# A change to a kernel

A Trainium2 kernel in raw Bass. Each change is traced through the code before it is run; then its result is given, and at the end why.

## The inputs

From the reference program:

~~~python
D_MODEL = 1024
BATCH = 1
SEQ = 512
DEPTH = 1
ATTN_HEADS = 8
ATTN_HEAD_DIM = 64
ATTN_WIDTH = ATTN_HEADS * ATTN_HEAD_DIM
IDX_HEADS = 8
IDX_DIM = 64
TOPK_MAX = 256
Q_BLOCK = 128
REL_BUCKETS = 32
REL_MAX_DISTANCE = 128
RWKV_HEADS = 8
RWKV_HEAD_DIM = 64
RWKV_WIDTH = RWKV_HEADS * RWKV_HEAD_DIM
DECAY_LORA = 64
AAA_LORA = 64
GATE_LORA = 160
FFN_HIDDEN = ((8 * D_MODEL + 3 * 256 - 1) // (3 * 256)) * 256
RMS_EPS = 1e-6
GN_EPS = 64e-5
ATTN_SPLITS = (ATTN_WIDTH, ATTN_WIDTH, ATTN_WIDTH, IDX_HEADS * IDX_DIM, IDX_DIM, IDX_HEADS)
RWKV_SPLITS = (RWKV_WIDTH, RWKV_WIDTH, RWKV_WIDTH, DECAY_LORA, AAA_LORA, GATE_LORA)
ATTN_IN = sum(ATTN_SPLITS)
RWKV_IN = sum(RWKV_SPLITS)
GATE_IN = 2 * D_MODEL
IN_WIDTH = ATTN_IN + RWKV_IN + GATE_IN
_first_inputs = first_inputs
_narrow_inputs = first_inputs
CHUNK = 64
D_RNN = 1280
RNN_HEADS = 20
RNN_HEAD_DIM = D_RNN // RNN_HEADS
CONV_WIDTH = 4
LRU_C = 8.0
D_SGU = 1024
SGU_GROUPS = 8
SGU_BLOCK = 128
N_BRANCH = 2
def setup_inputs(seed=0):
    out = dict(first_inputs(seed))
    for name, value in second_inputs(seed + 1).items():
        if name != "x":
            out[name + "_2"] = value
    for name, value in third_inputs(seed + 2).items():
        if name != "x":
            out[name + "_3"] = value
    return out
def setup_inputs(seed=0):
    import zlib
    import numpy as np
    out = dict(_drawn_inputs(seed))
    spreads = {}
    factors = {'norm_mix_g_2': 2.677,
     'lru_lambda_2': 82.104,
     'a_log_3': 2.977,
     'g_norm_mlp_3': 2.869,
     'conv_w_2': 26.448,
     'conv_b_2': 55.36,
     'lru_w_a_2': 29.344,
     'lru_b_a_2': 64.0,
     'lru_w_x_2': 25.672,
     'lru_b_x_2': 64.0,
     'w_branch_a_2': 8.0}
    for name, (base, spread) in spreads.items():
        noise = np.random.default_rng([zlib.crc32(name.encode()), seed]).standard_normal(out[name].shape)
        drawn = base * np.exp(spread * noise) if base else spread * noise
        out[name] = __import__('jax').numpy.asarray(drawn.astype(out[name].dtype))
    for name, factor in factors.items():
        out[name] = (out[name] * factor).astype(out[name].dtype)
    return out
~~~

## The kernel

This version passes the check below. Parts that the changes do not touch are left out, as marked.

~~~python
from contextlib import ExitStack
import numpy as np
import concourse.bass as bass
from concourse import mybir
F32 = mybir.dt.float32
F32R = mybir.dt.float32r
ALU = mybir.AluOpType
ACT = mybir.ActivationFunctionType
P = 128
T = 512
NT = T // P
D = 1024
DC = D // P
HD = 64
RING = 4
# ... lines 16 to 23 left out
LN2 = float(np.log(2.0))
# ... lines 25 to 27 left out
PARTS2 = [8, 8, 8, 8]
HIDDEN = 8
# ... lines 30 to 36 stand in the diff
VEC = {}
_at = 0
# ... lines 39 to 56 left out
def constants():
# ... lines 58 to 73 left out
        at = CST["level"][0] + n * P
# ... lines 75 to 77 left out
    sel = np.zeros((P, 4, P))
# ... lines 79 to 91 left out
        self.made, self.seen = {}, {}
    def up(self, sem):
        self.made[sem.name] = self.made.get(sem.name, 0) + 1
        return 1
    def own(self, sem):
        return self.made[sem.name]
    def next(self, sem, k=1):
        self.seen[sem.name] = self.seen.get(sem.name, 0) + k
        return self.seen[sem.name]
def program(nc, a, out):
    ctx = ExitStack()
    with ctx:
# ... lines 104 to 108 left out
        xh = ctx.enter_context(nc.sbuf_tensor("xh", [P, DC, T], F32R))
# ... lines 110 to 112 left out
        slab_high = ctx.enter_context(nc.sbuf_tensor("slab_high", [P, RING, SLAB * P], F32R))
# ... lines 114 to 118 left out
        work = ctx.enter_context(nc.sbuf_tensor("work", [P, NW * T], F32))
        work_r = [nc.alloc_sbuf_tensor_at(f"work_r{g}", [P, min(GROUP, NW - g * GROUP) * T], F32R,
                                          offset=work_at + g * GROUP * T * 4) for g in range(-(-NW // GROUP))]
        bank = [ctx.enter_context(nc.psum_tensor(f"bank{i}", [P, T], F32)) for i in range(8)]
        sems = {}
        def S(name):
            if name not in sems:
                sems[name] = ctx.enter_context(nc.semaphore(name))
            return sems[name]
        psum_for = {"act": S("psum_for_act"), "dve": S("psum_for_dve"),
                    "act_beside": S("beside_for_act"), "dve_beside": S("beside_for_dve")}
# ... lines 130 to 132 left out
        def W(i, n=1):
            if i >= NW:
                g, k = divmod(i - NW, DC)
                return (x_raw if g else xh_plain)[:, k:k + n, :].rearrange("p c t -> p (c t)")
            return work[:, i * T:(i + n) * T]
        def W3(i, n):
            return W(i, n).rearrange("p (c t) -> p c t", c=n)
# ... lines 140 to 147 left out
        def C(name, i=0, n=None):
            at, w = CST[name]
            return cst[:, at + i:at + i + (n or w)]
        def V(name, i=0):
            at = VEC[name][0] + i
            return vec[:, at:at + 1]
        def SM(i, n=1):
            return small[:, i:i + n]
# ... lines 156 to 159 left out
        ident = C("ident")
        ones = C("ones")
        pair = C("pair")
        def feed_forward(up, n_up, down, parts):
# ... lines 164 to 177 stand in the diff
        merge_slabs = MERGE_SLABS
# ... lines 179 to 193 left out
        entries = {
# ... lines 195 to 199 left out
            "up3_0": (0, "ffn3", list(range(26, 34)), list(range(40, 48)), (48, 49, 50)),
# ... lines 201 to 214 stand in the diff
        block = ctx.enter_context(nc.Block())
        @block.tensor
        def _(pe):
# ... lines 218 to 222 left out
            def hand(b, who):
                handed[who] += 1
                last[b] = (evac_by[who], handed[who])
                return 1
            def mark(stage):
                handed_at[stage] = dict(handed)
# ... lines 229 to 235 left out
            def dense(stage, n_slabs, kc, moving, whos, ready):
                handed_at[stage] = dict(handed)
                who_of = [whos[p % len(whos)] for p in range(RING)]
                each = {w: who_of.count(w) for w in ("act", "dve")}
                rank = [who_of[:p].count(who_of[p]) for p in range(RING)]
                base, hand0 = slabs[0], dict(handed)
                def some(i, count, first):
                    for j in range(count):
                        slot = (base + j) % RING
                        pe.wait_ge(S("slab_split"), i * RING + (base + j + 1))
                        if first:
                            if last[j]:
                                pe.wait_ge(*last[j])
                        else:
                            pe.wait_ge(evac_by[who_of[j]], hand0[who_of[j]] + rank[j] + 1 +
                                       each[who_of[j]] * (i - 1))
                        for k in range(kc):
                            if first and j == 0 and ready is not None:
                                pe.wait_ge(ready, n.next(ready))
                            at = slice(k * P, (k + 1) * P)
                            one, ins = product(j, (slab_high[:, slot, at], slab_low[:, slot, at]), moving(k),
                                               k == 0, k == kc - 1)
                            if k == 0:
                                one.then_inc(begun, 1)
                        ins.then_inc(psum_for[who_of[j]], 1)
                whole, rest = divmod(n_slabs, RING)
                some(0, RING, True)
                if whole > 1:
                    with pe.Fori(1, whole) as i:
                        some(i, RING, False)
                if rest:
                    some(whole, rest, False)
                slabs[0] += n_slabs
                for g in range(n_slabs):
                    w = who_of[g % RING]
                    handed[w] += 1
                    last[g % RING] = (evac_by[w], handed[w])
            early = [0]
            early_blocks = [None]
            def early_gates(products):
                for _ in range(products):
                    t, k = divmod(early[0], DC)
                    b = t % 4
                    if k == 0:
                        slot = slabs[0] % RING
                        slabs[0] += 1
                        pe.wait_ge(S("slab_split"), slabs[0])
                        if last[b]:
                            pe.wait_ge(*last[b])
                        early_blocks[0] = slot
                    slot, at = early_blocks[0], slice(k * P, (k + 1) * P)
                    one, ins = product(b, (slab_high[:, slot, at], slab_low[:, slot, at]), (xh[:, k, :], xl[:, k, :]),
                                       k == 0, k == DC - 1)
                    if k == 0:
                        one.then_inc(begun, 1)
                    if k == DC - 1:
                        ins.then_inc(S("gate_done"), 1)
                        last[b] = (S("gate_out"), t + 1)
                    early[0] += 1
            def merge(name, nb, high, low, n_tiles):
                layout = merge_slabs[name]
                mark(name)
                for j in range(DC):
                    at, left, c = -1, 0, 0
                    for g, width in enumerate(n_tiles):
# ... lines 301 to 303 left out
                        for k in range(width):
# ... lines 305 to 314 left out
                            one, ins = product(b, (slab_high[:, slot, col], slab_low[:, slot, col]),
# ... lines 316 to 329 left out
            def turn(parts, b, who, row=0):
                if last[b]:
                    pe.wait_ge(*last[b])
                for in_, at in parts:
                    m, f = in_.shape[0], in_.shape[-1]
                    ins = pe.transpose(bank[b][0:f, at:at + m], in_, ident[row:row + m, row:row + m])
                ins.then_inc(psum_for[who], hand(b, who))
                return last[b]
            def norm(stage):
                sum_tiles([W(entries[stage][4][0])], 4, "act", ones, S("squares_ready"))
            def entry(stage):
                high, low = entries[stage][2:4]
                mark(f"{stage}_entry")
                for j in range(RING):
# ... lines 344 to 348 left out
                    for k in range(DC):
# ... lines 350 to 352 left out
                        one, ins = product(j, (slab_high[:, slot, at], slab_low[:, slot, at]),
# ... lines 354 to 436 left out
            xnk = lambda k: (xh[:, k, :], xl[:, k, :])
# ... lines 438 to 535 left out
            def masked_products(ch, heads):
                cs = slice(ch * P, (ch + 1) * P)
# ... lines 538 to 547 left out
            def turn_operands(ch):
                cs = slice(ch * P, (ch + 1) * P)
# ... lines 550 to 569 left out
            def inverse_times(ch):
# ... lines 571 to 575 left out
                for h in range(8):
                    hs = slice(h * HD, (h + 1) * HD)
# ... lines 578 to 676 left out
            early_gates(32 * DC - early[0])
            merge("w_merge2", 2, 29, 11, [RC, 8])
# ... lines 679 to 684 stand in the diff
            for t in range(NT):
                turn([(W(8 + c)[:, t * P:(t + 1) * P], c * P) for c in range(4)], 4 + t % 2, "act")
            pe.wait_ge(S("decay_row"), n.next(S("decay_row")))
            for h in range(4):
                sel = C("sel", h * P, P)
# ... lines 690 to 716 left out
                pe.matmul(bank[7][:, :], ones, W(44), start=True, stop=True).then_inc(psum_for["act"], hand(7, "act"))
# ... lines 718 to 736 left out
            def squares_sum(h):
                pe.wait_ge(S("h_square"), n.next(S("h_square")))
                if last[7]:
# ... lines 740 to 745 stand in the diff
                b = 4 + i % 2
# ... lines 747 to 749 left out
                early_gates(IN_GLA + (half < 2))
# ... lines 751 to 774 left out
                if h and half == 32:
# ... lines 776 to 808 stand in the diff
                    b = 6 + m % 2
                    if last[b]:
                        pe.wait_ge(*last[b])
# ... lines 812 to 817 stand in the diff
                whole_inverse(merge_levels(26, 28, lambda lv: 38 + lv % 2,
                                           lambda h, c0=c0: mats[0:HD, h % 4, c0 + h // 4, 0, HD:P], begun_at,
                                           lambda lv: early_gates(IN_LEVEL)), True)
            pe.wait_ge(*tokens)
            for ch in range(NT):
                cs = slice(ch * P, (ch + 1) * P)
                hs = [slice(h * P, (h + 1) * P) for h in range(4)]
                if ch:
# ... lines 826 to 828 left out
                    for h in range(4):
                        ins = pe.matmul(bank[4][:, hs[h]], W(8 + h)[:, cs], W(41)[:, hs[h]], start=True, stop=True)
                    ins.then_inc(psum_for["dve"], hand(4, "dve"))
                    pe.wait_ge(*last[4])
                if last[5]:
                    pe.wait_ge(*last[5])
                for h in range(4):
                    ins = pe.matmul(bank[5][:, hs[h]], W(22 + ch)[:, hs[h]], (W(39) if ch else W(34 + ch))[:, hs[h]],
                                    start=True, stop=True)
                ins.then_inc(psum_for["act"], hand(5, "act"))
                early_gates(IN_STATE)
                pe.wait_ge(*last[5])
                if last[6]:
                    pe.wait_ge(*last[6])
                for h in range(4):
                    if ch:
                        pe.matmul(bank[6][:, hs[h]], W(41)[:, hs[h]], W(30 + h)[:, cs], start=True, stop=False)
# ... lines 846 to 911 left out
        def _(act):
# ... lines 913 to 941 left out
            early = [0, 0]
# ... lines 943 to 954 left out
            def send_gates(products, until=None):
                ready = early[1] // DC
                early[1] += products
                while early[0] < (ready if until is None else until):
                    send_gate()
            def tiles(stage):
                base = n.seen.get(psum_for["act"].name, 0)
                assert base == handed_at[stage]["act"], (stage, base, handed_at[stage])
                return base
            def copy_tiles(stage, total, dst, fn=None):
                base = tiles(stage)
                def evacuate(i, b):
                    act.wait_ge(psum_for["act"], i * RING + (base + b + 1))
                    if fn is None:
                        act.copy(dyn(dst, i * RING + b), bank[b][:, :]).then_inc(evac, 1)
                    else:
                        act.activation(dyn(dst, i * RING + b), bank[b][:, :], fn).then_inc(evac, 1)
                steps_of(stage, total, evacuate)
                n.seen[psum_for["act"].name] = base + total
                n.made[evac.name] = base + total
                act.wait_ge(evac, base + total)
            def high_next():
                if to_split[0] < total_slabs:
                    high_part(to_split[0])
                to_split[0] += 1
# ... lines 980 to 1079 left out
            eps = {}
# ... lines 1081 to 1300 left out
            act.activation(SM(0, RC), vec[:, VEC["lam"][0]:VEC["lam"][0] + RC], ACT.Abs).then_inc(chain, n.up(chain))
            act.wait_ge(chain, n.own(chain))
            act.activation(SM(0, RC), SM(0, RC), ACT.Exp, scale=-1.0).then_inc(S("lam_exp"), n.up(S("lam_exp")))
            act.wait_ge(S("lam_exp"), n.own(S("lam_exp")))
            act.wait_ge(S("conv_done"), n.next(S("conv_done")))
            for c in range(RC):
                act.wait_ge(psum_for["act"], n.next(psum_for["act"]))
                act.activation(W(31 + c), bank[4][:, :], ACT.Sigmoid, bias=V("ba", c)).then_inc(evac, n.up(evac))
                act.wait_ge(psum_for["act"], n.next(psum_for["act"]))
                act.activation(W(c), bank[5][:, :], ACT.Sigmoid, bias=V("bx", c)).then_inc(evac, n.up(evac))
            act.wait_ge(evac, n.own(evac))
            act.wait_ge(S("softplus_ready"), n.next(S("softplus_ready")))
            for c in range(RC):
                act.activation(W(41 + c), W(31 + c), ACT.Tanh, scale=SM(20 + c)).then_inc(chain, n.up(chain))
            act.wait_ge(chain, n.own(chain))
            send_gates(0, 16 + 1)
            for c in range(RC):
                act.activation(W(31 + c), W(31 + c), ACT.Exp, scale=SM(30 + c)).then_inc(chain, n.up(chain))
# ... lines 1319 to 1333 left out
            act.activation(W(45), bank[5][:, :], ACT.Ln, bias=eps[1e-06], scale=1.0 / D).then_inc(evac, n.up(evac))
            act.wait_ge(evac, n.own(evac))
            act.activation(W(45), W(45), ACT.Exp, scale=-0.5).then_inc(S("v_rstd"), n.up(S("v_rstd")))
            act.wait_ge(S("v_rstd"), n.own(S("v_rstd")))
            send_gates(0, 16 + EARLY_2 + 2)
            for t in range(NT):
                for hf in range(2):
# ... lines 1341 to 1347 stand in the diff
            act.dma_start(a["x_kept_2"], W3(0, DC)).then_inc(S("x_stored"), 16)
            m0 = tiles("in_m")
            for t in range(18 - RING):
                high_next()
# ... lines 1352 to 1354 left out
                act.copy(W(12 + t if t < 6 else t - 6), bank[t % RING][:, :]).then_inc(evac, 1)
# ... lines 1356 to 1359 left out
            act.activation(W(18)[0:4, :], W(16)[0:4, :], ACT.Identity, bias=V("bi")[0:4]).then_inc(chain, n.up(chain))
            act.activation(W(19)[0:4, :], W(17)[0:4, :], ACT.Identity, bias=V("bf")[0:4]).then_inc(chain, n.up(chain))
            act.wait_ge(chain, n.own(chain))
            act.activation(W(20)[0:4, :], W(19)[0:4, :], ACT.Abs).then_inc(chain, n.up(chain))
            act.wait_ge(chain, n.own(chain))
            act.activation(W(20)[0:4, :], W(20)[0:4, :], ACT.Exp, scale=-1.0).then_inc(chain, n.up(chain))
            act.wait_ge(chain, n.own(chain))
            act.activation(W(20)[0:4, :], W(20)[0:4, :], ACT.Ln, bias=eps["one"][0:4])\
                .then_inc(S("lf_parts"), n.up(S("lf_parts")))
            act.wait_ge(S("lf_parts"), n.own(S("lf_parts")))
            for c in range(4):
                act.activation(W(12 + c), W(12 + c), ACT.Sigmoid).then_inc(chain, n.up(chain))
            act.wait_ge(psum_for["act"], n.next(psum_for["act"]))
            act.copy(SM(100, 16), bank[4][:, 0:16]).then_inc(evac, n.up(evac))
            act.wait_ge(evac, n.own(evac))
            for t in range(NT):
                act.wait_ge(psum_for["act"], n.next(psum_for["act"]))
                act.copy(W(25 + t), bank[4 + t % 2][:, :]).then_inc(evac, n.up(evac))
                act.wait_ge(evac, n.own(evac))
            act.wait_ge(S("m_sum"), n.next(S("m_sum")))
# ... lines 1380 to 1385 stand in the diff
                    act.activation(W(29 + s)[:, s * P:T], W(29 + s)[:, s * P:T], ACT.Exp, scale=-1.0)\
                        .then_inc(S("exps3_ready"), n.up(S("exps3_ready")))
                act.wait_ge(psum_for["act"], n.next(psum_for["act"]))
                act.copy(W(41), bank[6][:, :]).then_inc(evac, n.up(evac))
# ... lines 1390 to 1393 left out
                act.activation(W(44), bank[7][:, :], ACT.Ln, bias=eps[1e-06], scale=1.0 / P)\
                    .then_inc(evac, n.up(evac))
                act.wait_ge(evac, n.own(evac))
                act.activation(W(44), W(44), ACT.Exp, scale=-0.5).then_inc(S("h_rstd"), n.up(S("h_rstd")))
                act.wait_ge(S("h_rstd"), n.own(S("h_rstd")))
# ... lines 1399 to 1404 stand in the diff
                act.wait_ge(psum_for["act"], n.next(psum_for["act"]))
                act.activation(W(26 + c), bank[4 + c % 2][:, :], ACT.Identity, bias=V("bgla", c))\
                    .then_inc(evac, n.up(evac))
                act.wait_ge(evac, n.own(evac))
            act.activation(W(18, 4), W(26, 4), ACT.Abs).then_inc(chain, n.up(chain))
            act.wait_ge(chain, n.own(chain))
            act.activation(W(18, 4), W(18, 4), ACT.Exp, scale=-1.0).then_inc(chain, n.up(chain))
            act.wait_ge(chain, n.own(chain))
            act.activation(W(18, 4), W(18, 4), ACT.Ln, bias=eps["one"]).then_inc(S("lf_parts"), n.up(S("lf_parts")))
            act.wait_ge(S("lf_parts"), n.own(S("lf_parts")))
            act.activation(W(12, 4), W(12, 4), ACT.Silu).then_inc(chain, n.up(chain))
            act.wait_ge(chain, n.own(chain))
            for t in range(NT):
                act.wait_ge(psum_for["act"], n.next(psum_for["act"]))
                act.copy(W(22 + t), bank[6 + t % 2][:, :]).then_inc(evac, n.up(evac))
                act.wait_ge(evac, n.own(evac))
            def head_out(h):
                act.wait_ge(psum_for["act"], n.next(psum_for["act"]))
                act.mul(W(8 + h), bank[6][:, :], float(P) ** (-0.5)).then_inc(evac, n.up(evac))
                act.wait_ge(evac, n.own(evac))
                act.activation(W(42 + h % 2), W(8 + h), ACT.Square).then_inc(S("h_square"), n.up(S("h_square")))
# ... lines 1426 to 1431 stand in the diff
                    act.wait_ge(S("exponent_ready"), n.next(S("exponent_ready")))
                    e = W(28 + lvl % 2).rearrange("p (n s t) -> p n s t", s=2, t=half)
                    dd = W(26 + lvl % 2).rearrange("p (n s t) -> p n s t", s=2, t=half)
                    act.activation(e[:, :, 0, :], dd[:, :, 0, :], ACT.Exp, scale=-1.0 / 16)\
                        .then_inc(chain, n.up(chain))
                    act.activation(e[:, :, 1, :], dd[:, :, 1, :], ACT.Exp, scale=1.0 / 16)\
                        .then_inc(S("exps3_ready"), n.up(S("exps3_ready")))
                    lvl += 1
                send_gates(IN_GLA + (half < 2))
                if h and half == 64:
# ... lines 1442 to 1492 stand in the diff
                act.wait_ge(evac, n.own(evac))
            for t in range(NT):
                act.wait_ge(psum_for["act"], n.next(psum_for["act"]))
                act.copy(W(34 + t), bank[4 + t % 2][:, :]).then_inc(evac, n.up(evac))
                act.wait_ge(evac, n.own(evac))
            mats = W(42, 8).rearrange("p (h n s t) -> p h n s t", h=4, n=NT, s=2)
            for c0 in range(0, NT, 2):
                if c0 == 0:
                    act.wait_ge(S("mats_ready"), n.next(S("mats_ready")))
                pack_blocks([mats[:, :, ch, 0, :] for ch in (c0, c0 + 1)], 29, 4)
# ... lines 1503 to 1508 left out
            for ch in range(NT):
                act.wait_ge(psum_for["act"], n.next(psum_for["act"]))
                act.copy(W(40), bank[5][:, :]).then_inc(evac, n.up(evac))
# ... lines 1512 to 1524 left out
            for c in range(4):
                act.activation(W(c), W(c), ACT.Exp, scale=-0.5).then_inc(S("y_rstd"), n.up(S("y_rstd")))
# ... lines 1527 to 1530 left out
        def _(dve):
# ... lines 1532 to 1627 left out
            def residual(stage):
                def add(i, b):
# ... lines 1630 to 1794 left out
            def add_max(g):
# ... lines 1796 to 1799 left out
                dve.tensor_tensor_reduce(out=W(57 + b)[:, 0:w], in0=bank[4 + b][:, 0:w], in1=W(55 + b)[:, 0:w],
                    scale=1.0, scalar=-3e+38, op0=ALU.add, op1=ALU.max, accum_out=SM(208 + b))\
# ... lines 1802 to 1842 left out
            for c in range(4):
                for t in range(NT):
                    cs = slice(t * P, (t + 1) * P)
# ... lines 1846 to 2067 left out
            dve.tensor_tensor_scan(W(20)[r4, :], C("ones", 0, 1)[r4].broadcast_to([4, T]), W(19)[r4, :], 0.0,
                ALU.mult, ALU.add)\
# ... lines 2070 to 2081 left out
            for h in range(4):
# ... lines 2083 to 2089 left out
                for s in range(NT):
# ... lines 2091 to 2098 left out
                    dve.tensor_tensor(dg, dg, C("incl"), ALU.mult).then_inc(sig, n.up(sig))
# ... lines 2100 to 2115 left out
                dve.wait_ge(S("h_rstd"), n.next(S("h_rstd")))
                sig = S("m_done") if h == 3 else chain
# ... lines 2118 to 2123 stand in the diff
            dve.wait_ge(chain, n.own(chain))
            for c in range(4):
                dve.tensor_tensor_scan(W(18 + c), C("ones", 0, 1).broadcast_to([P, T]), W(18 + c), 0.0, ALU.mult,
                    ALU.add)\
# ... lines 2128 to 2183 left out
            for c in range(12):
                dve.wait_ge(evac_by["act"], handed_at["in_d"]["act"] + c + 1)
                dve.tensor_scalar(W(18 + c), W(c), V("conv3", 36 + c), None, ALU.mult).then_inc(chain, n.up(chain))
# ... lines 2187 to 2235 stand in the diff
                for ch in range(NT):
                    cs = slice(ch * P, (ch + 1) * P)
                    sig = S("b_rows") if (h, ch) == (3, 3) else chain
# ... lines 2239 to 2244 stand in the diff
                dve.tensor_tensor(W(30 + h), W(18 + h), W(42 + h), ALU.mult).then_inc(chain, n.up(chain))
                dve.tensor_tensor(W(34 + h), W(22 + h), W(46 + h), ALU.mult).then_inc(chain, n.up(chain))
            dve.tensor_copy(SM(120, 16).rearrange("p (h n) -> p h n", h=4), W(42,
# ... lines 2248 to 2255 stand in the diff
                    dve.wait_ge(psum_for["dve"], n.next(psum_for["dve"]))
                    dve.tensor_tensor(mats[:, h, ch], bank[6 + m % 2][:, 0:2 * P].rearrange("p (s t) -> p s t", s=2),
                        m2, ALU.mult)\
                        .then_inc(evac, n.up(evac))
                    dve.wait_ge(evac, n.own(evac))
                    sig = S("mats_ready") if m == 4 * NT - 1 else chain
# ... lines 2262 to 2268 stand in the diff
                inverse_start([mats[:, :, ch, 0, :] for ch in (c0, c0 + 1)], 27, 4)
# ... lines 2270 to 2272 left out
                coupling_block(eight(22 + c0))
            for ch in range(NT):
                if ch:
                    dve.wait_ge(psum_for["dve"], n.next(psum_for["dve"]))
                    dve.tensor_tensor(W(39), W(34 + ch), bank[4][:, :], ALU.subtract).then_inc(evac, n.up(evac))
                    dve.wait_ge(evac, n.own(evac))
                if ch < NT - 1:
                    dve.wait_ge(psum_for["dve"], n.next(psum_for["dve"]))
                    if ch == 0:
                        dve.tensor_copy(W(41), bank[7][:, :]).then_inc(evac, n.up(evac))
                        dve.wait_ge(evac, n.own(evac))
                    else:
                        for h in range(4):
                            hs = slice(h * P, (h + 1) * P)
# ... lines 2287 to 2305 left out
        def _(pool):
# ... lines 2307 to 2310 left out
            def low_parts(n_slabs):
# ... lines 2312 to 2314 left out
                def some(i, count):
                    for j in range(count):
                        slot = (s0 + j) % RING
                        pool.wait_ge(S("slab_high"), i * RING + (s0 + j + 1))
                        pool.tensor_tensor(slab_low[:, slot, :], slab[:, slot, :], plain(slab_high[:, slot, :]),
                                           ALU.subtract).then_inc(S("slab_split"), 1)
# ... lines 2321 to 2347 left out
            early = [0, 0, 0]
# ... lines 2349 to 2382 left out
            early = [AFTER_ATTENTION] + [AFTER_ATTENTION * DC] * 2
# ... lines 2384 to 2423 left out
            early = [0, 0, 0]
# ... lines 2425 to 2448 left out
        at = np.cumsum([0] + layout) * P
# ... lines 2450 to 2455 left out
    for at, c, k in parts:
        t[:, at:at + k] = w[:, c:c + k]
    return _tile(t, slice(0, P))
def arrays_of(i):
# ... lines 2460 to 2470 left out
    tiles = [_tile(w, slice(c * P, (c + 1) * P)) for c in range(16)]
# ... lines 2472 to 2521 left out
    W_ = 512
    m0, l0 = 0, 4 * W_ + 8
    d0 = l0 + 4 * W_ + 16
# ... lines 2525 to 2557 left out
~~~

## The check

Each version is built for the chip and then run in the instruction-level simulator with its race detector on. The run must end, and the outputs must be finite and agree with the reference within bounds. A version can fail by a data race, a semaphore race, a deadlock, NaN or inf, wrong values, a read of memory that it has not written, or a refusal by the build. The simulator fills memory that was never written with NaN and refuses most reads of bytes that still belong to an earlier tile.

## Change 1, to the kernel above

~~~diff
--- before.py
+++ after.py
@@ -30,7 +30,7 @@
 RC = 1280 // P
 MERGE_SLABS = {"w_merge1": [8], "w_merge2": [6, 6, 6], "w_merge3": [6, 6]}
 GATES = {1: 2, 2: 2, 3: 3}
-EARLY_2, EARLY_M, EARLY_L = 6, 3, 6
+EARLY_2, EARLY_M, EARLY_L = 6, 5, 8
 STAGING = 3
 NREL = T + P
 BUCKETS = 32
@@ -164,14 +164,17 @@
             ups = [(up, n_up * sum(parts[:p]), n_up * k, DC) for p, k in enumerate(parts)]
             downs = [(f"{down}_{p}", 0, DC, k) for p, k in enumerate(parts)]
             return [ups[0]] + [x for p in range(1, len(parts)) for x in (ups[p], downs[p - 1])] + [downs[-1]]
+        AHEAD_M, AHEAD_L, IN_GDN, FIRST_D = 16, 16, (16, 16), 12
         stream = [("w_in_a", 0, 32, DC), ("w_gates1", 0, 16, DC), ("w_merge1", 0, 8, 0), ("w_out1", 0, DC, DC)]
         stream += feed_forward("w_gu", 2, "w_down1", PARTS1)
         stream += [("w_in_b", 0, 2 * RC, DC), ("w_gates2", 0, EARLY_2, DC), ("w_uv", 0, 16, DC),
                    ("w_gates2", EARLY_2, 16 - EARLY_2, DC), ("w_merge2", 0, 24, 0), ("w_out2", 0, DC, DC)]
         stream += feed_forward("w_up2", 1, "w_down2", PARTS2)
         stream += [("w_in_m", 0, 18, DC), ("w_gates3", 0, EARLY_M, DC), ("w_in_l", 0, 16, DC),
-                   ("w_gates3", EARLY_M, EARLY_L, DC), ("w_in_d", 0, 16, DC),
-                   ("w_gates3", EARLY_M + EARLY_L, 24 - EARLY_M - EARLY_L, DC), ("w_merge3", 0, 16, 0),
+                   ("w_gates3", EARLY_M, EARLY_L, DC), ("w_in_d", 0, FIRST_D, DC),
+                   ("w_gates3", EARLY_M + EARLY_L, IN_GDN[0] // DC, DC), ("w_in_d", FIRST_D, 16 - FIRST_D, DC),
+                   ("w_gates3", EARLY_M + EARLY_L + IN_GDN[0] // DC,
+                    24 - EARLY_M - EARLY_L - IN_GDN[0] // DC, DC), ("w_merge3", 0, 16, 0),
                    ("w_out3", 0, DC, DC)]
         stream += feed_forward("w_up3", 1, "w_down3", PARTS2)
         total_slabs = sum(x[2] for x in stream)
@@ -201,14 +204,14 @@
             "end": (0, None, None, None, (48, 49, 50)),
         }
         TWICE = (59, 60, 61)
-        IN_ATTENTION, IN_SEQUENCE, IN_MLSTM, IN_GLA, IN_LEVEL, IN_STATE = 4, 0, 6, 1, 3, 4
+        IN_ATTENTION, IN_SEQUENCE, IN_MLSTM, IN_GLA, IN_LEVEL, IN_STATE = 4, 0, 6, 1, 0, 8
         AFTER_ATTENTION = 16
-        IN_GDN = (16, 32)
         shift_tiles = list(range(16, 30)) + [31]
         TOPK_STEPS = 6
         SHIFT_FROM = 16
         GLA_STEPS = [(h, half) for h in range(4) for half in (256, 128, 64, 32, 16, 8, 4, 2, 1, 0)]
         WEIGHTS = (32, 45)
+        ROW, ROW_WORK = 58, 59
         handed_at = {}
         PRODUCTS, WHOLE, LEVEL_X, PACKED = (40, NW + DC), (50, NW), (48, NW + 2), (53, NW + 4)
         HEADS_IN = {4: (0, 1, 2), 5: (3, 4, 5), 6: (6, 7)}
@@ -679,6 +682,7 @@
             tail("2", 50, PARTS2, ["act"])
             entry("in_m")
             dense("in_m", 18 - RING, DC, xnk, ["act"], xn_split)
+            early_gates(AHEAD_M)
             pe.wait_ge(S("gates_ready"), n.next(S("gates_ready")))
             turn([(W(21)[0:4, t * P:(t + 1) * P], 4 * t) for t in range(NT)], 4, "act")
             mark("c_turned")
@@ -740,6 +744,7 @@
                     pe.wait_ge(*last[7])
                 pe.matmul(bank[7][:, :], ones, W(42 + h % 2), start=True, stop=True)\
                     .then_inc(psum_for["act"], hand(7, "act"))
+            early_gates(AHEAD_L)
             weights_at = {}
             lvl = 0
             for i, (h, half) in enumerate(GLA_STEPS):
@@ -776,33 +781,25 @@
                     squares_sum(h - 1)
             weighted_values(3)
             squares_sum(3)
-            dense("in_d", 16, DC, xnk, ["act"], None)
+            dense("in_d", FIRST_D, DC, xnk, ["act"], None)
             mark("gdn")
             early_gates(IN_GDN[0])
             for c in range(8):
                 sum_tiles([W(0 + c)], 4 + c % 2, "act", ones, S("qk_square"))
             pe.wait_ge(S("decay_row"), n.next(S("decay_row")))
             pe.wait_ge(S("beta_ready"), n.next(S("beta_ready")))
-            turn([(W(48)[32:36, t * P:(t + 1) * P], 4 * t) for t in range(NT)], 4, "dve", row=32)
+            turn([(W(ROW)[32:36, t * P:(t + 1) * P], 4 * t) for t in range(NT)], 6, "dve", row=32)
             for h in range(4):
                 sel = C("sel", h * P, P)
-                if last[5]:
-                    pe.wait_ge(*last[5])
-                pe.matmul(bank[5][:, :], sel[32:36, :], W(48)[32:36, :], start=True, stop=True)\
-                    .then_inc(psum_for["dve"], hand(5, "dve"))
-                if last[6 + h % 2]:
-                    pe.wait_ge(*last[6 + h % 2])
-                pe.matmul(bank[6 + h % 2][:, :], sel[32:36, :], W(17)[32:36, :], start=True, stop=True)\
-                    .then_inc(psum_for["dve"], hand(6 + h % 2, "dve"))
-            early_gates(IN_GDN[1])
-            pe.wait_ge(S("operands_ready"), n.next(S("operands_ready")))
+                for b, row in ((7, W(ROW)), (6, W(17))):
+                    if last[b]:
+                        pe.wait_ge(*last[b])
+                    pe.matmul(bank[b][:, :], sel[32:36, :], row[32:36, :], start=True, stop=True)\
+                        .then_inc(psum_for["dve"], hand(b, "dve"))
+            dense("in_d_rest", 16 - FIRST_D, DC, xnk, ["act"], None)
+            mark("gdn_slabs_done")
+            pe.wait_ge(S("kq_ready"), n.next(S("kq_ready")))
             kq = W(0, 8).rearrange("p (h n s t) -> p h n s t", h=4, n=NT, s=2)
-            for t in range(NT):
-                cs = slice(t * P, (t + 1) * P)
-                turn([(W(34 + c)[:, cs], c * P) for c in range(4)], 4 + t % 2, "act")
-            for t in range(NT):
-                cs = slice(t * P, (t + 1) * P)
-                tokens = turn([(W(26 + c)[:, cs], c * P) for c in range(4)], 4 + t % 2, "act")
             for h in range(4):
                 for ch in range(NT):
                     m = h * NT + ch
@@ -812,6 +809,14 @@
                     pe.matmul(bank[b][:, 0:2 * P], W(22 + h)[:, ch * P:(ch + 1) * P], kq[:, h,
                         ch].rearrange("p s t -> p (s t)"), start=True, stop=True)\
                         .then_inc(psum_for["dve"], hand(b, "dve"))
+                    early_gates(1)
+            pe.wait_ge(S("operands_ready"), n.next(S("operands_ready")))
+            for t in range(NT):
+                cs = slice(t * P, (t + 1) * P)
+                turn([(W(34 + c)[:, cs], c * P) for c in range(4)], 4 + t % 2, "act")
+            for t in range(NT):
+                cs = slice(t * P, (t + 1) * P)
+                tokens = turn([(W(26 + c)[:, cs], c * P) for c in range(4)], 4 + t % 2, "act")
             mats = W(42, 8).rearrange("p (h n s t) -> p h n s t", h=4, n=NT, s=2)
             for c0 in range(0, NT, 2):
                 begun_at = turn_start(26, 4)
@@ -1341,7 +1346,7 @@
                     act.wait_ge(psum_for["act"], n.next(psum_for["act"]))
                     act.copy(W(37 + 2 * t + hf), bank[6 + hf][:, :]).then_inc(evac, n.up(evac))
             send_gates(0, 32)
-            early[1] = 32 * DC
+            early[1] = 32 * DC + AHEAD_M
             merge("w_merge2", 2, 58, 29, 11, RC + 8, a["x_kept_1"], 50)
             tail("2", PARTS2, relu_up, "in_m")
             act.wait_ge(S("x_normed"), n.next(S("x_normed"), DC))
@@ -1380,6 +1385,7 @@
             act.activation(W(24)[0:4, :], W(24)[0:4, :], ACT.Exp, scale=-1.0)\
                 .then_inc(S("decay_row"), n.up(S("decay_row")))
             act.wait_ge(S("decay_row"), n.own(S("decay_row")))
+            send_gates(0, 32 + AHEAD_M // DC)
             for h in range(4):
                 for s in range(NT):
                     act.wait_ge(S("exponent_ready"), n.next(S("exponent_ready")))
@@ -1399,6 +1405,21 @@
                 send_gates(IN_MLSTM)
                 send_gates(0)
             send_gates(0, 32 + EARLY_M)
+            act.activation(W(17)[32:36, :], W(17)[32:36, :], ACT.Sigmoid)\
+                .then_inc(S("beta_ready"), n.up(S("beta_ready")))
+            act.wait_ge(S("beta_ready"), n.own(S("beta_ready")))
+            act.activation(W(ROW)[32:36, :], W(16)[32:36, :], ACT.Identity, bias=V("dtb")[32:36])\
+                .then_inc(chain, n.up(chain))
+            act.wait_ge(chain, n.own(chain))
+            act.activation(W(ROW_WORK)[32:36, :], W(ROW)[32:36, :], ACT.Abs).then_inc(chain, n.up(chain))
+            act.wait_ge(chain, n.own(chain))
+            act.activation(W(ROW_WORK)[32:36, :], W(ROW_WORK)[32:36, :], ACT.Exp, scale=-1.0)\
+                .then_inc(chain, n.up(chain))
+            act.activation(SM(60)[32:36], V("alog")[32:36], ACT.Exp).then_inc(chain, n.up(chain))
+            act.wait_ge(chain, n.own(chain))
+            act.activation(W(ROW_WORK)[32:36, :], W(ROW_WORK)[32:36, :], ACT.Ln, bias=eps["one"][32:36])\
+                .then_inc(S("lf_parts"), n.up(S("lf_parts")))
+            act.wait_ge(S("lf_parts"), n.own(S("lf_parts")))
             act.wait_ge(S("m_done"), n.next(S("m_done")))
             copy_tiles("in_l", 16, W3(0, 16))
             for c in range(4):
@@ -1426,6 +1447,8 @@
             def head_square(h):
                 act.wait_ge(psum_for["act"], n.next(psum_for["act"]))
                 act.copy(W(37 + h), bank[7][:, :]).then_inc(evac, n.up(evac))
+            early[1] += AHEAD_L
+            send_gates(0, 32 + EARLY_M + AHEAD_L // DC)
             lvl = 0
             for h, half in GLA_STEPS:
                 if half:
@@ -1442,51 +1465,47 @@
                     head_out(h - 1)
                 if h and half == 16:
                     head_square(h - 1)
+            send_gates(0, 32 + EARLY_M + EARLY_L)
             head_out(3)
             head_square(3)
             act.wait_ge(evac, n.own(evac))
             act.activation(W(37, 4), W(37, 4), ACT.Ln, bias=eps[1e-06], scale=1.0 / P).then_inc(chain, n.up(chain))
             act.wait_ge(chain, n.own(chain))
             act.activation(W(37, 4), W(37, 4), ACT.Exp, scale=-0.5).then_inc(S("h_rstd"), n.up(S("h_rstd")))
-            send_gates(0, 32 + EARLY_M + EARLY_L)
             act.wait_ge(S("h_used"), n.next(S("h_used")))
-            copy_tiles("in_d", 16, W3(0, 16))
-            act.activation(W(17)[32:36, :], W(17)[32:36, :], ACT.Sigmoid)\
-                .then_inc(S("beta_ready"), n.up(S("beta_ready")))
-            act.wait_ge(S("beta_ready"), n.own(S("beta_ready")))
-            act.activation(W(48)[32:36, :], W(16)[32:36, :], ACT.Identity, bias=V("dtb")[32:36])\
-                .then_inc(chain, n.up(chain))
-            act.wait_ge(chain, n.own(chain))
-            act.activation(W(49)[32:36, :], W(48)[32:36, :], ACT.Abs).then_inc(chain, n.up(chain))
-            act.wait_ge(chain, n.own(chain))
-            act.activation(W(49)[32:36, :], W(49)[32:36, :], ACT.Exp, scale=-1.0).then_inc(chain, n.up(chain))
-            act.wait_ge(chain, n.own(chain))
-            act.activation(W(49)[32:36, :], W(49)[32:36, :], ACT.Ln, bias=eps["one"][32:36])\
-                .then_inc(chain, n.up(chain))
-            act.wait_ge(chain, n.own(chain))
-            act.activation(SM(60)[32:36], V("alog")[32:36], ACT.Exp).then_inc(S("lf_parts"), n.up(S("lf_parts")))
-            act.wait_ge(S("lf_parts"), n.own(S("lf_parts")))
-            act.wait_ge(S("conv3_done"), n.next(S("conv3_done")))
-            act.activation(W(18, 12), W(18, 12), ACT.Silu).then_inc(chain, n.up(chain))
+            copy_tiles("in_d", FIRST_D, W3(0, FIRST_D))
+            act.wait_ge(S("conv3_keys"), n.next(S("conv3_keys")))
+            act.activation(W(18, 8), W(18, 8), ACT.Silu).then_inc(chain, n.up(chain))
             act.wait_ge(chain, n.own(chain))
             for c in range(8):
                 act.activation(W(c), W(18 + c), ACT.Square).then_inc(S("qk_square"), n.up(S("qk_square")))
-            send_gates(0, 41 + IN_GDN[0] // DC)
+            send_gates(0, 32 + EARLY_M + EARLY_L + IN_GDN[0] // DC)
             for c in range(8):
                 act.wait_ge(psum_for["act"], n.next(psum_for["act"]))
                 act.activation(W(c), bank[4 + c % 2][:, :], ACT.Ln, bias=eps[1e-06]).then_inc(evac, n.up(evac))
                 act.wait_ge(evac, n.own(evac))
             for c in range(8):
                 act.activation(W(c), W(c), ACT.Exp, scale=-0.5).then_inc(S("qk_rstd"), n.up(S("qk_rstd")))
+            d0 = tiles("in_d_rest")
+            for t in range(16 - FIRST_D):
+                high_next()
+                act.wait_ge(psum_for["act"], d0 + t + 1)
+                act.copy(W(FIRST_D + t), bank[t % RING][:, :]).then_inc(evac, 1)
+                if t == 0:
+                    act.wait_ge(S("b_rows"), n.next(S("b_rows")))
+                    act.activation(W(38, 4), W(38, 4), ACT.Exp).then_inc(chain, n.up(chain))
+                    act.activation(W(42, 4), W(42, 4), ACT.Exp).then_inc(chain, n.up(chain))
+                    act.activation(W(46, 4), W(46, 4), ACT.Exp).then_inc(S("decays_ready"), n.up(S("decays_ready")))
+            n.seen[psum_for["act"].name] = d0 + 16 - FIRST_D
+            n.made[evac.name] = d0 + 16 - FIRST_D
+            act.wait_ge(S("decays_ready"), n.own(S("decays_ready")))
+            act.wait_ge(S("conv3_done"), n.next(S("conv3_done")))
+            act.activation(W(26, 4), W(26, 4), ACT.Silu).then_inc(S("values_ready"), n.up(S("values_ready")))
+            act.wait_ge(evac, n.own(evac))
             act.activation(W(12, 4), W(12, 4), ACT.Silu).then_inc(chain, n.up(chain))
             act.wait_ge(chain, n.own(chain))
-            act.wait_ge(S("b_rows"), n.next(S("b_rows")))
-            act.activation(W(42, 4), W(42, 4), ACT.Exp).then_inc(chain, n.up(chain))
-            act.activation(W(46, 4), W(46, 4), ACT.Exp).then_inc(chain, n.up(chain))
-            act.activation(W(38, 4), W(38, 4), ACT.Exp).then_inc(S("decays_ready"), n.up(S("decays_ready")))
-            act.wait_ge(S("decays_ready"), n.own(S("decays_ready")))
-            send_gates(0, 41 + sum(IN_GDN) // DC)
-            early[1] = 41 * DC + sum(IN_GDN)
+            early[1] = (32 + EARLY_M + EARLY_L) * DC + sum(IN_GDN)
+            send_gates(0, early[1] // DC)
             for t in range(NT):
                 act.wait_ge(psum_for["act"], n.next(psum_for["act"]))
                 act.copy(W(18 + t), bank[4 + t % 2][:, :]).then_inc(evac, n.up(evac))
@@ -2118,6 +2137,20 @@
                 dve.scalar_tensor_tensor(W(50 + h), W(43), V("hm", h), W(44), ALU.mult, ALU.mult)\
                     .then_inc(sig, n.up(sig))
                 dve.wait_ge(sig, n.own(sig))
+            r = slice(32, 36)
+            dve.wait_ge(S("lf_parts"), n.next(S("lf_parts")))
+            dve.scalar_tensor_tensor(W(ROW_WORK)[r, :], W(ROW)[r, :], 0.0, W(ROW_WORK)[r, :], ALU.max, ALU.add)\
+                .then_inc(chain, n.up(chain))
+            dve.wait_ge(chain, n.own(chain))
+            dve.tensor_scalar(W(ROW_WORK)[r, :], W(ROW_WORK)[r, :], SM(60)[r], -1.0, ALU.mult, ALU.mult)\
+                .then_inc(chain, n.up(chain))
+            dve.wait_ge(chain, n.own(chain))
+            for t in range(NT):
+                cs = slice(t * P, (t + 1) * P)
+                sig = S("decay_row") if t == NT - 1 else chain
+                dve.tensor_tensor_scan(W(ROW)[r, cs], ones[r, :], W(ROW_WORK)[r, cs], 0.0, ALU.mult, ALU.add)\
+                    .then_inc(sig, n.up(sig))
+            dve.wait_ge(S("decay_row"), n.own(S("decay_row")))
             dve.wait_ge(S("lf_parts"), n.next(S("lf_parts")))
             dve.scalar_tensor_tensor(W(18, 4), W(26, 4), 0.0, W(18, 4), ALU.min, ALU.subtract)\
                 .then_inc(chain, n.up(chain))
@@ -2187,49 +2220,21 @@
                 dve.wait_ge(chain, n.own(chain))
                 for k in (2, 1, 0):
                     sh = 3 - k
-                    sig = S("conv3_done") if (c, k) == (11, 0) else chain
+                    sig = S("conv3_done") if (c, k) == (11, 0) else S("conv3_keys") if (c, k) == (7, 0) else chain
                     dve.scalar_tensor_tensor(W(18 + c)[:, sh:T], W(c)[:, 0:T - sh], V("conv3", 12 * k + c),
                         W(18 + c)[:, sh:T], ALU.mult, ALU.add)\
                         .then_inc(sig, n.up(sig))
                     dve.wait_ge(sig, n.own(sig))
-            r = slice(32, 36)
-            dve.wait_ge(S("lf_parts"), n.next(S("lf_parts")))
-            dve.scalar_tensor_tensor(W(49)[r, :], W(48)[r, :], 0.0, W(49)[r, :], ALU.max, ALU.add)\
-                .then_inc(chain, n.up(chain))
-            dve.wait_ge(chain, n.own(chain))
-            dve.tensor_scalar(W(49)[r, :], W(49)[r, :], SM(60)[r], -1.0, ALU.mult, ALU.mult)\
-                .then_inc(chain, n.up(chain))
-            dve.wait_ge(chain, n.own(chain))
-            for t in range(NT):
-                cs = slice(t * P, (t + 1) * P)
-                sig = S("decay_row") if t == NT - 1 else chain
-                dve.tensor_tensor_scan(W(48)[r, cs], ones[r, :], W(49)[r, cs], 0.0, ALU.mult, ALU.add)\
-                    .then_inc(sig, n.up(sig))
-            dve.wait_ge(S("decay_row"), n.own(S("decay_row")))
-            for c in range(8):
-                dve.wait_ge(S("qk_rstd"), n.next(S("qk_rstd")))
-                if c < 4:
-                    dve.scalar_tensor_tensor(W(18 + c), W(18 + c), float(P) ** (-0.5), W(c), ALU.mult, ALU.mult)\
-                        .then_inc(chain, n.up(chain))
-                else:
-                    dve.tensor_tensor(W(18 + c), W(18 + c), W(c), ALU.mult).then_inc(chain, n.up(chain))
-                    dve.wait_ge(chain, n.own(chain))
             dve.wait_ge(psum_for["dve"], n.next(psum_for["dve"]))
-            dve.tensor_copy(SM(100, 16), bank[4][:, 0:16]).then_inc(evac, n.up(evac))
+            dve.tensor_copy(SM(100, 16), bank[6][:, 0:16]).then_inc(evac, n.up(evac))
             dve.wait_ge(evac, n.own(evac))
             kq = W(0, 8).rearrange("p (h n s t) -> p h n s t", h=4, n=NT, s=2)
             v3 = lambda i: W(i).rearrange("p (n t) -> p n t", n=NT)
             for h in range(4):
-                dve.wait_ge(psum_for["dve"], n.next(psum_for["dve"]))
-                dve.tensor_copy(W(42 + h), bank[5][:, :]).then_inc(evac, n.up(evac))
-                dve.wait_ge(psum_for["dve"], n.next(psum_for["dve"]))
-                dve.tensor_copy(W(8 + h), bank[6 + h % 2][:, :]).then_inc(evac, n.up(evac))
+                for b, at in ((7, 42 + h), (6, 8 + h)):
+                    dve.wait_ge(psum_for["dve"], n.next(psum_for["dve"]))
+                    dve.tensor_copy(W(at), bank[b][:, :]).then_inc(evac, n.up(evac))
                 dve.wait_ge(evac, n.own(evac))
-                dve.tensor_tensor(kq[:, h, :, 0, :], v3(22 + h), v3(8 + h), ALU.mult).then_inc(chain, n.up(chain))
-                dve.tensor_copy(kq[:, h, :, 1, :], v3(18 + h)).then_inc(chain, n.up(chain))
-                dve.tensor_tensor(W(26 + h), W(26 + h), W(8 + h), ALU.mult).then_inc(chain, n.up(chain))
-                dve.wait_ge(chain, n.own(chain))
-            for h in range(4):
                 dve.tensor_tensor(v3(46 + h), v3(42 + h)[:, :, 127:128].broadcast_to([P, NT, P]), v3(42 + h),
                     ALU.subtract)\
                     .then_inc(chain, n.up(chain))
@@ -2239,8 +2244,26 @@
                     dve.tensor_scalar(W(38 + h)[:, cs], W(42 + h)[:, cs], SM(100 + 4 * ch + h), 0.0, ALU.subtract,
                         ALU.min)\
                         .then_inc(sig, n.up(sig))
+            for c in range(8):
+                dve.wait_ge(S("qk_rstd"), n.next(S("qk_rstd")))
+                if c < 4:
+                    dve.scalar_tensor_tensor(W(18 + c), W(18 + c), float(P) ** (-0.5), W(c), ALU.mult, ALU.mult)\
+                        .then_inc(chain, n.up(chain))
+                else:
+                    dve.tensor_tensor(W(18 + c), W(18 + c), W(c), ALU.mult).then_inc(chain, n.up(chain))
+            dve.wait_ge(chain, n.own(chain))
+            for h in range(4):
+                sig = S("kq_ready") if h == 3 else chain
+                dve.tensor_copy(kq[:, h, :, 1, :], v3(18 + h)).then_inc(chain, n.up(chain))
+                dve.tensor_tensor(kq[:, h, :, 0, :], v3(22 + h), v3(8 + h), ALU.mult).then_inc(sig, n.up(sig))
+            dve.wait_ge(S("kq_ready"), n.own(S("kq_ready")))
+            mats = W(42, 8).rearrange("p (h n s t) -> p h n s t", h=4, n=NT, s=2)
+            m2 = C("strict", 0, 2 * P).rearrange("p (s t) -> p s t", s=2)
             dve.wait_ge(S("decays_ready"), n.next(S("decays_ready")))
+            dve.wait_ge(S("values_ready"), n.next(S("values_ready")))
             for h in range(4):
+                dve.tensor_tensor(W(26 + h), W(26 + h), W(8 + h), ALU.mult).then_inc(chain, n.up(chain))
+                dve.wait_ge(chain, n.own(chain))
                 dve.tensor_tensor(v3(8 + h), kq[:, h, :, 0, :], v3(42 + h), ALU.mult).then_inc(chain, n.up(chain))
                 dve.tensor_tensor(W(30 + h), W(18 + h), W(42 + h), ALU.mult).then_inc(chain, n.up(chain))
                 dve.tensor_tensor(W(34 + h), W(22 + h), W(46 + h), ALU.mult).then_inc(chain, n.up(chain))
@@ -2248,8 +2271,6 @@
                 4).rearrange("p (h n t) -> p h n t", h=4, n=NT)[:, :, :, 127])\
                 .then_inc(S("operands_ready"), n.up(S("operands_ready")))
             dve.wait_ge(S("operands_ready"), n.own(S("operands_ready")))
-            mats = W(42, 8).rearrange("p (h n s t) -> p h n s t", h=4, n=NT, s=2)
-            m2 = C("strict", 0, 2 * P).rearrange("p (s t) -> p s t", s=2)
             for h in range(4):
                 for ch in range(NT):
                     m = h * NT + ch
@@ -2262,7 +2283,6 @@
                     dve.tensor_tensor(mats[:, h, ch], mats[:, h, ch], W(38 + h)[:,
                         ch * P:(ch + 1) * P].unsqueeze(1).broadcast_to([P, 2, P]), ALU.mult)\
                         .then_inc(sig, n.up(sig))
-                    dve.wait_ge(sig, n.own(sig))
             for c0 in range(0, NT, 2):
                 if c0:
                     dve.wait_ge(S("inverse_whole"), 2 * (NT + 1))
~~~

### Trace

1. Hunks in diff order.
 - EARLY_M goes 3 to 5 and EARLY_L 6 to 8.
 - The stream splits `w_in_d` into 12 slabs, 2 gate slabs, then 4 slabs.
 - IN_LEVEL is 0, IN_STATE 8, IN_GDN (16, 16); ROW is 58 and ROW_WORK 59.
 - PE: `early_gates(AHEAD_M)` and `early_gates(AHEAD_L)` are added (banks 0-3).
 - PE: GDN turns its decay row into bank 6 and broadcasts through banks 7 and 6. `in_d_rest` follows, then the 16 kq products (banks 6, 7), then the eight turns of W(34..37) and W(26..29) (banks 4, 5).
 - ACT: gate sends are adjusted, and the beta and decay rows move before GLA (W17, W58, W59, SM60, `lf_parts`, `beta_ready`). `in_d` is copied in two parts. `conv3_keys` and `values_ready` are new.
 - DVE: the row scan moves before GLA and the row broadcasts move before `qk_rstd`. `kq_ready` is new. The W(26+h) scaling moves after `values_ready`. The wait after each mats multiply is removed.

2. Do gate products match slabs?
 - mLSTM: 16 + 4·6 = 40 = 5·8.
 - GLA: 40 steps give 40, plus 8 for half 1 and 0 over four heads, plus 16 = 64 = 8·8.
 - GDN: 16 = 2 slabs before the last four `in_d` slabs.
 - The stream then has 24-13-2 = 9 gate slabs. The kq loop takes 16 products (2 slabs).
 ACT: `early[1]` is 272 before mLSTM, 296 after, 312, then 360 = 45·8, which equals 32+5+8. Later it is 360+32 = 392 = 49·8. The counts agree.

3. Can AHEAD_M hang? PE needs two split gate slabs before the turn into bank 4. The old mLSTM code already needed the second slab at product 9 of 12, before ACT's `send_gates(6)` could send anything. `send_gates(0, 32 + AHEAD_M // DC)` then sends t=32 and 33 before the head loop. The splitting lines inside `send_gate` are left out. Nothing printed shows a cycle.

4. `in_d_rest`: PE's dense of 4 has whole = 1, rest = 0, banks 0-3. ACT uses `d0 + t + 1` and `bank[t % RING]`, destinations W(12..15). `tiles` asserts equality with `handed_at`: 12 copies and 8 squares are seen, against the same 12 + 8 handed to act; the turn and broadcasts go to dve. Old W(12..15) are released by `h_used`. At t=0 ACT waits for `b_rows`. DVE issues it after reading banks 6 and 7, before any `qk_rstd` wait, and PE fills those banks before the dense. No cycle.

5. Rows: who writes W(16) and W(17) at partitions 32:36? The in_m copy `W(12 + t if t < 6 ...)` writes them at t=4 and 5. Both `in_l` and `in_d` copy only W(0..15). ACT writes W58/W59 first, and waits on chain before each dependent step. SM(60) is complete before Ln, so `lf_parts` covers it. `lf_parts` order is mLSTM, row, GLA on both ACT and DVE. Whether an omitted GLA line uses W58 or W59 cannot be seen.

6. Early DVE work. `conv3_keys` fires at c=7, k=0. ACT then changes W(18..25) and W(0..7), while DVE handles c=8..11 with W(8..11) and W(26..29), which are disjoint. The broadcasts write W(42+h) and W(8+h) after conv. After `b_rows`, DVE touches W(38..49) next only after `decays_ready`. PSUM order is bank 6, then (7, 6) four times, on both engines. The PE's operands are SBUF, its outputs PSUM, and partitions 32:36 match on both operands.

7. kq: the eight rstd multiplies end with `dve.wait_ge(chain, ...)` before kq overwrites W(0..7). `kq_ready` rides on the last s=0 multiply, which follows the s=1 copy. PE reads kq and W(22+h); the operands loop writes only W(26..37) and W(8..11). ACT's later W(18+t) copies follow turns that wait for `operands_ready`. This closes.

8. The removed wait: does `inverse_start` see finished mats? For c0=0 it reads ch 0 and 1, so the latest is m=13. DVE waits for the evac of m=14's and m=15's first multiplies, issued after m=13's second. The Trainium skill's PSUM page calls VectorE's queue strict FIFO. `b_rows` already depended on earlier chain operations in this way. The removed wait is not the weak point. For c0=2 the `inverse_whole` wait intervenes.

9. What did the old PE order protect? Previously PE issued turns of W(34..37), turns of W(26..29), then the kq products. DVE received m=15 in PSUM only after the PE transposes reading W(26..29), since PE matmuls complete in program order. After the change PE issues kq m=0..15 first, then
 `tokens = turn([(W(26 + c)[:, cs], c * P) for c in range(4)], 4 + t % 2, "act")`.
 DVE's psum wait for m=15 therefore says nothing about these turns.

10. What does DVE do next? After m=15 it enters `for c0 in range(0, NT, 2)`. At c0=0, `if c0:` skips the `inverse_whole` wait, and it runs `inverse_start([mats[:, :, ch, 0, :] for ch in (c0, c0 + 1)], 27, 4)`. The listing leaves nothing between the two. The body is left out, but the argument 27 names W(27) beside PE's `turn_start(26, 4)`, `merge_levels(26, 28, ...)` and ACT's `pack_blocks(..., 29, 4)`. The `inverse_whole` wait at c0=2 marks this call as one that reuses those tiles. W(27) is also the c=1 operand of all four value turns.

11. Does anything else hold DVE back? `operands_ready` goes from DVE to PE, the wrong direction. ACT's `mats_ready` also leaves DVE. ACT's own pack into W(29) comes after it has copied all W(34+t) turns, so that write is ordered. DVE has no printed wait on ACT or on PE's `tokens`.
 Timing at m=15: PE has the last gate product, four turns of W(34..37), then four of W(26..29). Banks 4 and 5 alternate, and each reuse waits for ACT. ACT itself first drains gates 47 and 48. DVE has two small multiplies left. The overlap is likely in practice, and the absence of an edge is independent of timing.

12. Could the same reorder expose W(26+h) earlier? The scaling of W(26+h) comes before `operands_ready`, so only the overwrite after the mats loop is exposed. The last turns would otherwise transpose inverse data in place of values.

13. Weighing: slab counts, ACT/DVE handshakes and row moves close. The one ordering the move removes is PE's read of W(27) before the DVE `inverse_start` write. The body of that helper is unseen and could hold a wait on ACT, which leaves room for a pass. The forecast is a data race on the W(26..29) tiles, met before any wrong value reaches an output.

Verdict before the run: it fails with a data race (chance of passing: 33 in 100).

### Result

The version failed with a data race.

~~~text
RaceCondition: Single-core race (core 0)
READ(work) without proper synchronization with prior op WRITE(work) which is DVE instruction #1657, but this READ is only synchronized with DVE instructions through #1647.
Prior Instruction I-22769 : DVE TensorTensor wait:S[dve_chain]>=523 out=[dt.float32@work_set+13824:[[31744, 128], [1, 512]]] in=[dt.float32@cst_set+2176:[[2752, 128], [0, 8], [1, 64]], dt.float32@work_set+13824:[[31744, 128], [1, 512]]] op=AluOpType.subtract  update:S[inverse_start]++1
Current Instruction I-10699 :  PE Matmult out=[dt.float32@bank4_set+128:[[512, 128], [1, 128]]] in=[dt.float32@cst_set:[[2752, 128], [1, 128]], dt.float32@work_set+13824:[[31744, 128], [1, 128]]] start_tensor_calc=True stop_tensor_calc=True is_transpose=True tile_size=(128, 128) tile_position=(0, 0) 
~~~

## Trying a fix

Steps 9 to 11 found this. Offset 13824 is 27 * 512, so `work_set+13824` is W(27). The prior write, DVE #1657, signals `inverse_start`; the current read, PE I-10699 into `bank4_set+128`, fits the c=1 transpose of a value turn, which had DVE only through #1647.

~~~diff
--- before.py
+++ after.py
@@ -2284,4 +2284,5 @@
                         ch * P:(ch + 1) * P].unsqueeze(1).broadcast_to([P, 2, P]), ALU.mult)\
                         .then_inc(sig, n.up(sig))
+            dve.wait_ge(evac_by["act"], handed_at["gdn_slabs_done"]["act"] + 2 * NT)
             for c0 in range(0, NT, 2):
                 if c0:
~~~

The mark `gdn_slabs_done` precedes eight turns handed to act; the gates count on `gate_out` and the kq products on dve. ACT's eighth copy therefore follows every transpose of W(26..29), and DVE now waits for it. `mats_ready` is signalled before the wait, and all kq results are already taken, so no printed cycle appears. Later ACT increments follow the counted ones. The remaining risk is a second fault later in the inverse or the state loop, which the first one hid. Chance of passing: 84 in 100.

The patched version passed the check.

The run confirms that the added wait closes the race and that the check finds no second fault behind it; the patched version was not run on a chip. It cures the fault and keeps the new order of products and turns. It gives up the overlap of the first `inverse_start` with the eight turns and ACT's copies of them. DVE needs only the reads finished, so it could wait instead for the increment of `psum_for["act"]` that PE's last value turn already makes; that is not run.

## Why change 1 failed

One engine may rewrite a tile that another engine reads only behind a wait that implies those reads are done, and no wait gave DVE that for the value turns. Before the change the turns preceded the products, and the Trainium skill's TensorE page says matmuls complete in program order, so product m=15 implied that the turns were done.

The skill's architecture page calls unsynchronized access to one memory by independent engines a real hazard, so a chip could transpose inverse data instead of values; that is not run.

The trace in hindsight. The forecast of a data race was right. Steps 9 to 11 decided it: the reorder, the unguarded c0=0 call, and W(27). The message confirms tile, engines and direction.

Recounted and sound: 40, 64 and 16 gate products; tiles 47 and 48; the final 392 = 49·8.

Step 10 inferred the write from argument 27, with the helper's body left out; the message settles it. Step 13's doubt, whether the helper holds a wait on ACT, is settled too: no such wait ordered the pair. Step 3 rested on left-out split lines, but the reported PE read comes after `early_gates(AHEAD_M)` in PE's program order, so the run did not hang there. Step 5's doubt about W58 and W59 is not settled by the failing run; the patched version keeps `ROW, ROW_WORK = 58, 59` and passed.

To carry over. When work is moved behind an instruction whose completion another engine waits on, list every tile the moved instructions read. Check that each later writer of those tiles on another engine still has a wait that implies those reads are done.
